# A change to a kernel

A Trainium2 kernel in Tile for eight cores. Each change is traced through the code before it is run; then its result is given, and at the end why.

## The inputs

From the reference program:

~~~python
D_MODEL = 1024
BATCH = 1
SEQ = 512
DEPTH = 2
GRID_W = 64
CTX_LEN = 256
N_HEADS = 16
HEAD_DIM = D_MODEL // N_HEADS
NA_ROWS = 8
NA_COLS = 16
CONV_WIDTH = 3
FFN_HIDDEN = -(-8 * D_MODEL // (3 * 256)) * 256
EPS = 1e-6
NEG_INF = -1e30
kernel_name = "hybrid_conv_natten_prefix_dit"
_drawn_inputs = setup_float32
def setup_float32(seed: int = 0) -> dict:
    key = jax.random.key(0)
    ks = jax.random.split(key, 18)
    D = D_MODEL
    n_conv = (DEPTH + 1) // 2
    n_attn = DEPTH // 2
    def nrm(k, shape):
        return jax.random.normal(k, shape, jnp.float32)
    def lin(k, shape, fan_in, gain=1.0):
        return nrm(k, shape) * (gain * fan_in ** -0.5)
    def norm_gain(k, shape):
        return 1.0 + 0.05 * nrm(k, shape)
    return {
        "x": nrm(ks[0], (BATCH, SEQ, D)),
        "c": nrm(ks[1], (BATCH, D)),
        "ctx": nrm(ks[2], (BATCH, CTX_LEN, D)),
        "c_ctx": nrm(ks[3], (D,)),
        "w_ada": lin(ks[4], (DEPTH, D, 6 * D), D, 0.5),
        "b_ada": 0.02 * nrm(ks[5], (DEPTH, 6 * D)),
        "norm_mix": norm_gain(ks[6], (DEPTH, D)),
        "norm_ffn": norm_gain(ks[7], (DEPTH, D)),
        "conv_w_in": lin(ks[8], (n_conv, D, 3 * D), D),
        "conv_w": lin(ks[9], (n_conv, CONV_WIDTH, D), CONV_WIDTH),
        "conv_w_out": lin(ks[10], (n_conv, D, D), D),
        "attn_w_qkv": lin(ks[11], (n_attn, D, 3 * D), D),
        "attn_q_norm": norm_gain(ks[12], (n_attn, HEAD_DIM)),
        "attn_k_norm": norm_gain(ks[13], (n_attn, HEAD_DIM)),
        "attn_rpb": 0.02 * nrm(ks[14], (n_attn, N_HEADS, 2 * NA_ROWS - 1, 2 * NA_COLS - 1)),
        "attn_w_out": lin(ks[15], (n_attn, D, D), D),
        "ffn_w_in": lin(ks[16], (DEPTH, D, 2 * FFN_HIDDEN), D),
        "ffn_w_out": lin(ks[17], (DEPTH, FFN_HIDDEN, D), FFN_HIDDEN),
    }
def setup_float32(seed=0):
    import zlib
    import numpy as np
    out = dict(_drawn_inputs(seed))
    spreads = {}
    factors = {'ctx': 2.89, 'norm_ffn': 2.809, 'attn_q_norm': 8.0, 'attn_k_norm': 8.0, 'attn_rpb': 200.0}
    for name, (base, spread) in spreads.items():
        noise = np.random.default_rng([zlib.crc32(name.encode()), seed]).standard_normal(out[name].shape)
        drawn = base * np.exp(spread * noise) if base else spread * noise
        out[name] = __import__('jax').numpy.asarray(drawn.astype(out[name].dtype))
    for name, factor in factors.items():
        out[name] = (out[name] * factor).astype(out[name].dtype)
    return out
def setup_inputs():
    return {k: jnp.asarray(v).astype(jnp.bfloat16) for k, v in setup_float32(0).items()}
~~~

## The kernel

This version passes the check below.

~~~python
from concourse import mybir
import concourse.bass as bass
from concourse.masks import make_identity
AF = mybir.ActivationFunctionType
ALU = mybir.AluOpType
AX = mybir.AxisListType
BF = mybir.dt.bfloat16
F32 = mybir.dt.float32
ALL = ("core_a", "core_b", "hbm")
GROUPS = [list(range(8))]
EPS = 1e-6
NEG = -1e30
D = 1024
HID = 2816
HS = HID // 8
def input_shard_spec():
    return {
        "c": (None, ALL),
        "c_ctx": (ALL,),
        "w_ada": (None, ALL, None),
        "conv_w": (None, None, ALL),
        "conv_w_out": (None, None, ALL),
        "attn_rpb": (None, ALL, None, None),
        "attn_w_out": (None, None, ALL),
        "ffn_w_out": (None, ALL, None),
    }
def kernel(tc, ins, outs):
    nc = tc.nc
    out = outs[0]
    from contextlib import ExitStack
    with ExitStack() as es:
        sb = es.enter_context(tc.sbuf_pool(name="sb", bufs=1))
        wk = es.enter_context(tc.sbuf_pool(name="wk", bufs=2))
        pp = es.enter_context(tc.psum_pool(name="pp", bufs=6))
        pa = es.enter_context(tc.psum_pool(name="pa", bufs=2))
        def big():
            return pp.tile([128, 512], F32, name="mm")
        def aux(dt=F32):
            return pa.tile([128, 512 if dt == F32 else 1024], dt, name="aux" if dt == F32 else "auxb", tag="aux")
        def pers(shape, dt, name, tag=None):
            return sb.tile(shape, dt, name=name, tag=tag or name)
        ET = mybir.EngineType
        es.enter_context(tc.manual_schedule(engines={ET.PE, ET.Activation, ET.DVE, ET.Pool, ET.SP}))
        pid_v = nc.vector.partition_id()
        pid_a = nc.scalar.partition_id()
        CH = ["A", "B", "C"]
        PW = 262
        modr0 = pers([128, 8, 32], F32, "modr0")
        modr1 = pers([128, 8, 6], F32, "modr1")
        modr2 = pers([128, 8, 14], F32, "modr2")
        zall = {c: pers([128, 8, 256], BF, "zall" + c) for c in CH}
        h1all = {c: pers([128, 8, PW], BF, "h1all" + c) for c in CH}
        rs0 = {c: pers([128, 8, 256], BF, "rs0" + c) for c in CH}
        h2all = {c: pers([128, 8, PW], BF, "h2all" + c) for c in CH}
        xall = {c: h2all[c][:].rearrange("p r f -> p (r f)")[:, 0:2048].rearrange("p (r k c) -> p r k c", r=8, k=8) for c in CH}
        oall = {"B": zall["A"], "C": zall["B"]}
        h3all = {"B": h1all["A"], "C": h1all["B"]}
        rs1 = {"B": rs0["A"], "C": rs0["B"]}
        fin = {"B": zall["C"], "C": rs0["C"]}
        recvs = [modr0, modr1, modr2] +  [d[c] for d in (zall, h1all, rs0, h2all) for c in CH] + \
                []
        cc = es.enter_context(tc.collective(replica_groups=GROUPS, shared_outs=[t[:] for t in recvs], sems=len(recvs) + 11))
        semi = [0]
        def send(dst, src, **kw):
            s = cc.sems[semi[0]]
            semi[0] += 1
            inc = cc.remote_dma_broadcast_einops(dst, src, remote_sem=s, **kw)
            cc.wait_inc(s, inc, acquire=[dst])
        AG = "R p f -> S p R f"
        A2A = "R p S f -> S p R f"
        SYNC = mybir.DependencyInfo(mybir.DependencyClass.Sync, mybir.DependencyReason.DATA)
        gate_on = [None]
        def gate(ins):
            gate_on[0] = ins
        def load(dst, src):
            i = nc.sync.dma_start(out=dst, in_=src)
            if gate_on[0] is not None:
                tc.add_manual_dep(i.ins, gate_on[0].ins.name, SYNC, reason="dma pacing")
                gate_on[0] = None
            return i
        cT = pers([128, 2], BF, "cT")
        wada = [pers([128, 6144], BF, "wada0", tag="wada")]
        prow = pers([128, 128], BF, "prow")
        prow2 = pers([35, 128], BF, "prow2")
        xtok = pers([96, 1024], BF, "xtok")
        wci = pers([128, 8, 3, 128], BF, "wci")
        xown = pers([128, 6, 128], BF, "xown")
        wco = pers([128, 8, 128], BF, "wco")
        nc.gpsimd.dma_start(out=cT[:, 0:1], in_=ins["c"].rearrange("b k -> k b"))
        nc.gpsimd.dma_start(out=cT[:, 1:2], in_=ins["c_ctx"].rearrange("(k b) -> k b", b=1))
        nc.scalar.preload_act_table_set("natural_log_exp_and_others")
        nc.scalar.dma_start(out=xtok[0:32, :], in_=ins["ctx"][0, bass.ds(pid_a * 32, 32), :])
        nc.scalar.dma_start(out=xtok[32:96, :], in_=ins["x"][0, bass.ds(pid_a * 64, 64), :])
        nc.scalar.dma_start(out=prow[0:96, :], in_=ins["b_ada"].rearrange("l (b c) -> (l b) c", c=128))
        nc.scalar.dma_start(out=prow[96:112, :], in_=ins["norm_mix"].rearrange("l (b c) -> (l b) c", c=128))
        nc.scalar.dma_start(out=prow[112:128, :], in_=ins["norm_ffn"].rearrange("l (b c) -> (l b) c", c=128))
        nc.vector.memset(prow2[:], 0.0)
        def load_wada(l, qs):
            for q in qs:
                load(wada[l][:, 1024 * q:1024 * q + 1024], ins["w_ada"][l, :, 1024 * q:1024 * q + 1024])
        def load_wco(q):
            load(wco[:, 4 * q:4 * q + 4], ins["conv_w_out"][0, 512 * q:512 * q + 512].rearrange("(k p) c -> p k c", p=128))
        def load_wci(j):
            for q in range(2):
                load(wci[:, 4 * q:4 * q + 4, j, :],
                     ins["conv_w_in"][0, 512 * q:512 * q + 512, bass.ds(pid_sp * 128 + j * 1024, 128)].rearrange("(k p) c -> p k c", p=128))
        load_wada(0, (0,))
        pid_sp = nc.sync.partition_id()
        load_wada(0, (1,))
        load_wci(2)
        load_wci(1)
        load(prow2[32:35, :], ins["conv_w"][0])
        load(prow2[0:30, 0:31], ins["attn_rpb"].rearrange("l h a b -> (l h a) b"))
        for i, nm in enumerate(("attn_q_norm", "attn_k_norm")):
            load(prow2[30 + i:31 + i, :].rearrange("o (h d) -> o h d", h=2), ins[nm][:, :].unsqueeze(1).to_broadcast([1, 2, 64]))
        wfi = []
        wfo = []
        def load_wfi(l, qs):
            if len(wfi) <= l:
                wfi.append(pers([128, 8, 2, HS], BF, "wfi%d" % l, tag="wfi"))
            for q in qs:
                for g in range(2):
                    load(wfi[l][:, 2 * q:2 * q + 2, g, :],
                         ins["ffn_w_in"][l, 256 * q:256 * q + 256, bass.ds(pid_sp * HS + g * HID, HS)].rearrange("(k p) c -> p k c", p=128))
        def load_wfo(l):
            wo = pers([128, 3, D], BF, "wfo%d" % l, tag="wfo")
            for k in range(2):
                load(wo[:, k, :], ins["ffn_w_out"][l, 128 * k:128 * k + 128, :])
            load(wo[0:96, 2, :], ins["ffn_w_out"][l, 256:352, :])
            wfo.append(wo)
        ident = pers([128, 128], BF, "ident")
        make_identity(nc, ident[:])
        identf = pers([128, 128], F32, "identf")
        ones = pers([128, 128], BF, "ones")
        nc.vector.memset(ones[:], 1.0)
        epst = pers([128, 1], F32, "epst")
        nc.vector.memset(epst[:], EPS)
        mhalf = pers([128, 4], F32, "mhalf")
        nc.vector.memset(mhalf[:], -0.5)
        bd = pers([128, 128], BF, "bd")
        sc = pers([128, 2], BF, "silc")
        ce = pers([128, 2], F32, "ce")
        nc.scalar.activation(ce[:], cT[:], AF.Exp, scale=-1.0)
        ce2 = pers([128, 2], F32, "ce2")
        nc.vector.tensor_scalar_add(ce2[:], ce[:], 1.0)
        nc.vector.reciprocal(ce2[:], ce2[:])
        nc.vector.tensor_mul(sc[:], cT[:], ce2[:])
        def ada(l, blocks):
            ps = aux()
            for i, b in enumerate(blocks):
                nc.tensor.matmul(ps[:, 2 * i:2 * i + 2], wada[l][:, 128 * b:128 * b + 128], sc[:], start=True, stop=True)
            return ps
        ss = pers([96, 2], F32, "ss")
        jk1 = wk.tile([96, 512], BF, name="jk1", bufs=1)
        jk2 = wk.tile([96, 512], BF, name="jk2", bufs=1)
        nc.scalar.activation(jk1[:], xtok[:, 0:512], AF.Square, accum_out=ss[:, 0:1])
        nc.vector.scalar_tensor_tensor(out=jk2[:], in0=xtok[:, 512:1024], scalar=1.0, in1=xtok[:, 512:1024], op0=ALU.mult, op1=ALU.mult, accum_out=ss[:, 1:2])
        sst = pers([96, 1], F32, "sst")
        nc.vector.tensor_add(sst[:], ss[:, 0:1], ss[:, 1:2])
        lnt = pers([96, 1], F32, "lnt")
        nc.scalar.activation(lnt[:], sst[:], AF.Ln, bias=epst[0:96, :], scale=1.0 / D)
        rst = pers([96, 1], F32, "rst")
        nc.scalar.activation(rst[:], lnt[:], AF.Exp, scale=-0.5)
        ps = ada(0, range(16))
        mp0 = pers([128, 32], F32, "mp0")
        nc.vector.tensor_copy(mp0[:], ps[:, 0:32])
        send(modr0[:], mp0[:], repeat=AG)
        dgx = pers([96, 96], BF, "dgx")
        nc.vector.tensor_scalar_mul(dgx[:], ident[0:96, 0:96], rst[:])
        ptx = [big() for _ in range(2)]
        for k in range(8):
            nc.tensor.matmul(ptx[k // 4][:, 96 * (k % 4):96 * (k % 4) + 96], xtok[:, 128 * k:128 * k + 128], dgx[:], start=True, stop=True)
        xs = pers([128, 3, 8, 32], BF, "xs")
        ptv = [p_[:, 0:384].rearrange("p (k c) -> p k c", c=96) for p_ in ptx]
        nc.vector.tensor_copy(xs[:, 0, 0:4, :], ptv[0][:, :, 0:32])
        gate(nc.scalar.copy(xs[:, 0, 4:8, :], ptv[1][:, :, 0:32]))
        load_wci(0)
        def send_x(t):
            send(xall[CH[t]].rearrange("p r k c -> p r (k c)"), xs[:, t].rearrange("p k c -> p (k c)"), repeat=AG)
        send_x(0)
        psb = aux(BF)
        nc.tensor.transpose(psb[:, 0:128], prow[:], ident[:])
        PB = pers([128, 128], F32, "PB")
        nc.vector.tensor_copy(PB[:], psb[:, 0:128])
        def warm(n):
            w_ = aux()
            for _ in range(n):
                nc.tensor.matmul(w_[:], ones[:], wada[0][:, 0:512], start=True, stop=True)
        warm(5)
        mod0 = pers([128, 16, 2], F32, "mod0")
        nc.vector.tensor_reduce(out=mod0[:].rearrange("p b c -> p (b c)"), in_=modr0[:].rearrange("p r f -> p f r"), axis=AX.X, op=ALU.add)
        nc.vector.tensor_add(mod0[:], mod0[:], PB[:, 0:16].unsqueeze(2).to_broadcast([128, 16, 2]))
        sA = pers([128, 8, 2], F32, "sA")
        nc.vector.scalar_tensor_tensor(out=sA[:], in0=mod0[:, 8:16, :], scalar=1.0, in1=PB[:, 96:104].unsqueeze(2).to_broadcast([128, 8, 2]), op0=ALU.add, op1=ALU.mult)
        for k in range(8):
            src = ptv[k // 4][:, k % 4, 32:96].rearrange("p (t c) -> p t c", c=32)
            if k < 4:
                nc.vector.tensor_scalar(out=xs[:, 1:3, k, :], in0=src, scalar1=sA[:, k, 0:1], scalar2=mod0[:, k, 0:1], op0=ALU.mult, op1=ALU.add)
            else:
                gx = nc.scalar.activation(xs[:, 1:3, k, :], src, AF.Identity, bias=mod0[:, k, 0:1], scale=sA[:, k, 0:1])
        gate(gx)
        load_wada(0, (2, 3, 4))
        load(xown[:, 0:2, :], ins["ctx"][0, :, bass.ds(pid_sp * 128, 128)].rearrange("(t p) c -> p t c", p=128))
        load_wco(0)
        send_x(1)
        send_x(2)
        xa = xall["A"]
        for k in range(8):
            if k % 3 == 2:
                nc.scalar.activation(xa[:, :, k, :], xa[:, :, k, :], AF.Identity, bias=mod0[:, k, 1:2], scale=sA[:, k, 1:2])
            else:
                nc.vector.tensor_scalar(out=xa[:, :, k, :], in0=xa[:, :, k, :], scalar1=sA[:, k, 1:2], scalar2=mod0[:, k, 1:2], op0=ALU.mult, op1=ALU.add)
        J = pers([31, 55], BF, "J")
        nc.gpsimd.memset(J[:], 0.0)
        nc.gpsimd.affine_select(out=J[:], in_=J[:], pattern=[[1, 55]], compare_op=ALU.not_equal, fill=1.0, base=-46, channel_multiplier=1)
        M16 = pers([16, 4, 16], F32, "M16")
        M8 = pers([16, 2, 8], F32, "M8")
        nc.gpsimd.memset(M16[:], 0.0)
        nc.gpsimd.memset(M8[:], 0.0)
        def keep_ge(ap, n, step, base, cm):
            nc.gpsimd.affine_select(out=ap, in_=ap, pattern=[[step, n]], compare_op=ALU.is_ge, fill=NEG, base=base, channel_multiplier=cm)
        keep_ge(M8[:, 0, :], 8, 1, 8, -1)
        keep_ge(M16[:, 0, 8:16], 8, -1, -9, 1)
        keep_ge(M16[:, 1, :], 16, 1, 0, -1)
        keep_ge(M16[:, 2, :], 16, -1, -1, 1)
        keep_ge(M16[:, 3, 0:8], 8, 1, 0, -1)
        keep_ge(M8[:, 1, :], 8, -1, -1, 1)
        def tok_rc(ap):
            return ap.rearrange("p (r c) -> p r c", c=32)
        def tok_cr(ap):
            return ap.rearrange("p (c r) -> p r c", r=8)
        zt = {"A": pers([128, 258], F32, "ztA"), "X": pers([128, 514], F32, "ztX")}
        nc.vector.memset(zt["A"][:, 0:1], 0.0)
        nc.vector.memset(zt["A"][:, 257:258], 0.0)
        nc.vector.memset(zt["X"][:, 0:1], 0.0)
        nc.vector.memset(zt["X"][:, 513:514], 0.0)
        def zview(ch, s):
            if ch == "A":
                return zt["A"][:, s:s + 256].rearrange("p (r c) -> p r c", c=32)
            o = 32 if ch == "C" else 0
            return zt["X"][:, s:s + 512].rearrange("p (r c) -> p r c", c=64)[:, :, o:o + 32]
        def conv_mm(ch, j):
            p_ = big()
            for k in range(8):
                nc.tensor.matmul(p_[:, 0:256], wci[:, k, j, :], xall[ch][:, :, k, :], start=(k == 0), stop=(k == 7))
            return p_
        def conv_cu(ch):
            pu = conv_mm(ch, 2)
            u = wk.tile([128, 256], F32, name="u")
            nc.scalar.copy(u[:], pu[:, 0:256])
            pc = conv_mm(ch, 1)
            nc.vector.tensor_mul(zview(ch, 1), tok_rc(pc[:, 0:256]), tok_rc(u[:]))
        def conv_b(ch):
            a = wk.tile([128, 256], F32, name="za")
            nc.scalar.mul(tok_rc(a[:]), zview(ch, 1), cw[:, 1:2])
            a2 = wk.tile([128, 256], F32, name="za2")
            nc.vector.scalar_tensor_tensor(out=tok_rc(a2[:]), in0=zview(ch, 0), scalar=cw[:, 0:1], in1=tok_rc(a[:]), op0=ALU.mult, op1=ALU.add)
            a3 = wk.tile([128, 256], F32, name="za3")
            nc.vector.scalar_tensor_tensor(out=tok_rc(a3[:]), in0=zview(ch, 2), scalar=cw[:, 2:3], in1=tok_rc(a2[:]), op0=ALU.mult, op1=ALU.add)
            pb = conv_mm(ch, 0)
            zs = pers([128, 256], BF, "zs" + ch)
            o_ = zs[:].rearrange("p (r c) -> p r c", c=32) if ch == "A" else tok_cr(zs[:])
            gate(nc.vector.tensor_mul(o_, tok_rc(pb[:, 0:256]), tok_rc(a3[:])))
            if ch == "A":
                load_wco(1)
                load_wfi(0, (0,))
            elif ch == "B":
                load(xown[:, 2:6, :], ins["x"][0, :, bass.ds(pid_sp * 128, 128)].rearrange("(t p) c -> p t c", p=128))
            gate_on[0] = None
            send(zall[ch][:], zs[:], repeat=AG)
        def norm_a(x1, s_ap, sh_ap, nm):
            pay = pers([128, PW], BF, "pay" + nm)
            sq = wk.tile([128, 256], BF, name="sq")
            nc.scalar.activation(sq[:], x1, AF.Square)
            nc.vector.tensor_scalar_mul(pay[:, 0:256], x1, s_ap)
            nc.vector.tensor_copy(pay[:, 256:257], sh_ap)
            nc.vector.memset(pay[:, 257:258], 0.0)
            return pay, sq
        def norm_b(ps_, dst, after=None):
            pay, sq = ps_
            ps = aux()
            for t in range(2):
                nc.tensor.matmul(ps[:, t:t + 1], sq[:, 128 * t:128 * t + 128], ones[:, 0:1], start=True, stop=True)
            nc.vector.tensor_copy(pay[:, 258:260], ps[:, 0:2])
            g_ = nc.vector.tensor_sub(pay[:, 260:262], ps[:, 0:2], pay[:, 258:260])
            send(dst[:], pay[:], repeat=AG)
            if after:
                gate(g_)
                after()
        def rn_a(all_):
            ms = wk.tile([128, 2], F32, name="ms")
            nc.vector.tensor_reduce(out=ms[:], in_=all_[:, :, 258:262].rearrange("p r (l t) -> p t r l", l=2), axis=AX.XY, op=ALU.add)
            ms2 = wk.tile([128, 2], F32, name="ms2")
            nc.vector.tensor_scalar(out=ms2[:], in0=ms[:], scalar1=1.0 / D, scalar2=EPS, op0=ALU.mult, op1=ALU.add)
            r_ = wk.tile([128, 2], F32, name="r_")
            nc.gpsimd.tensor_tensor(out=r_[:], in0=ms2[:], in1=mhalf[:, 0:2], op=ALU.pow)
            return r_
        def rn_d(r_):
            dd = wk.tile([128, 256], BF, name="dd")
            for t in range(2):
                nc.vector.tensor_scalar_mul(dd[:, 128 * t:128 * t + 128], ident[:], r_[:, t:t + 1])
            return dd
        def rn_b(dd):
            ps = aux()
            nc.tensor.matmul(ps[:, 0:256], ones[:], dd[:], start=True, stop=True)
            rb = wk.tile([128, 256], F32, name="rb")
            nc.scalar.copy(rb[:], ps[:, 0:256])
            return rb
        def own_mod(recv, l, j0, nj):
            m = pers([128, nj, 2], F32, "om%d_%d" % (l, j0))
            nc.vector.tensor_reduce(out=m[:].rearrange("p b c -> p (b c)"), in_=recv[:].rearrange("p r f -> p f r"), axis=AX.X, op=ALU.add)
            n_ = min(nj, 6)
            nc.vector.tensor_add(m[:, 0:n_], m[:, 0:n_], PBo[:, 6 * l + j0:6 * l + j0 + n_].unsqueeze(2).to_broadcast([128, n_, 2]))
            if nj > 6:
                nc.vector.tensor_add(m[:, 6:7], m[:, 6:7], PBo[:, 5:6].unsqueeze(2).to_broadcast([128, 1, 2]))
            return m
        def scaled(m_ap, g_ap, nm):
            s = pers([128, 2], F32, nm)
            nc.vector.scalar_tensor_tensor(out=s[:], in0=m_ap, scalar=1.0, in1=g_ap.to_broadcast([128, 2]), op0=ALU.add, op1=ALU.mult)
            return s
        ada_ps = {}
        def ada_mm(srcs, i0, nm):
            if nm not in ada_ps:
                ada_ps[nm] = aux()
            for i, (w_, b) in enumerate(srcs):
                nc.tensor.matmul(ada_ps[nm][:, 2 * (i0 + i):2 * (i0 + i) + 2], w_[:, 128 * b:128 * b + 128], sc[:], start=True, stop=True)
        def ada_fin(nj, dst, nm):
            mp = pers([128, 8, nj, 2], F32, "mpo" + nm)
            g_ = nc.vector.tensor_copy(mp[:], ada_ps[nm][:, 0:16 * nj].rearrange("p (j s c) -> p s j c", j=nj, s=8))
            send(dst[:], mp[:].rearrange("p s j c -> p s (j c)"), rearrange=A2A)
            return g_
        conv_cu("A")
        psb = aux(BF)
        nc.tensor.transpose(psb[:, 0:35], prow2[:], ident[0:35, 0:35])
        PC = pers([128, 35], F32, "PC")
        nc.vector.tensor_copy(PC[:], psb[:, 0:35])
        cw = PC[:, 32:35]
        conv_b("A")
        conv_cu("B")
        conv_cu("C")
        ada_mm([(wada[0], b) for b in range(16, 40)], 0, "0")
        gate(ada_fin(3, modr1, "0"))
        load_wfi(0, (1,))
        PBo = pers([128, 16], F32, "PBo")
        nc.vector.tensor_copy(PBo[:], PB[:].rearrange("p (g r) -> p g r", r=8)[:, :, bass.ds(pid_v, 1)].rearrange("p g o -> p (g o)"))
        conv_b("B")
        conv_b("C")
        xT = {c: pers([128, 256], F32, "xT" + c) for c in CH}
        pt = aux(BF)
        for t in range(2):
            nc.tensor.transpose(pt[:, 128 * t:128 * t + 128], xown[:, t, :], ident[:])
        nc.scalar.copy(xT["A"][:], pt[:, 0:256])
        def residual_x():
            pt = aux(BF)
            for t in range(4):
                nc.tensor.transpose(pt[:, 128 * t:128 * t + 128], xown[:, 2 + t, :], ident[:])
            for i, ch in enumerate("BC"):
                nc.scalar.copy(tok_cr(xT[ch][:]), pt[:, 0:512].rearrange("p (r c) -> p r c", c=64)[:, :, 32 * i:32 * i + 32])
        om0 = own_mod(modr1, 0, 2, 3)
        w5 = pers([128, 1024], BF, "w5")
        s2_0 = scaled(om0[:, 2, :], PBo[:, 14:15], "s2_0")
        x1 = {}
        def conv_out(ch):
            who = 1 if ch == "A" else 0
            ps = big()
            for k in range(8):
                nc.tensor.matmul(ps[:, 0:256], wco[:, k, :], zall[ch][:, k, :], start=(k == 0), stop=(k == 7))
            x1[ch] = pers([128, 256], F32, "x1" + ch)
            nc.vector.scalar_tensor_tensor(out=x1[ch][:], in0=ps[:, 0:256], scalar=om0[:, 0, who:who + 1], in1=xT[ch][:], op0=ALU.mult, op1=ALU.add)
            return norm_a(x1[ch][:], s2_0[:, who:who + 1], om0[:, 1, who:who + 1], "1" + ch)
        Rb = pers([31, 30], BF, "Rb")
        gG = pers([128, 1], F32, "gG")
        U = pers([16, 40, 30], BF, "U")
        TB = pers([16, 15, 2, 80], BF, "TB")
        SEG = {}
        tb_ops = []
        def u_mm(g):
            d0, nd = ((0, 16), (16, 16), (32, 8))[g]
            pu = aux()
            for i in range(nd):
                d = d0 + i - 8
                s0 = 31 - d
                nc.tensor.matmul(pu[0:16, 30 * i:30 * i + 30], J[:, s0:s0 + 16], Rb[:], start=True, stop=True)
            nc.scalar.copy(U[:, d0:d0 + nd, :].rearrange("p d f -> p (d f)"), pu[0:16, 0:30 * nd])
        o = 0
        for (seg, d, w, M) in ((("0", 0), 0, 8, M8[:, 0, :]), (("0", 1), 8, 16, M16[:, 0, :]), (("i", 0), -8, 16, M16[:, 1, :]),
                               (("i", 1), 8, 16, M16[:, 2, :]), (("3", 0), -8, 16, M16[:, 3, :]), (("3", 1), 8, 8, M8[:, 1, :])):
            SEG[seg] = (o, w)
            for h in range(2):
                tb_ops.append((d, w, M, h, o))
            o += w
        def tb(n):
            for _ in range(n):
                d, w, M, h, o = tb_ops.pop(0)
                uin = U[:, d + 8:d + 8 + w, :].rearrange("p w (h a) -> p h a w", h=2)
                nc.gpsimd.tensor_tensor(out=TB[:, :, h, o:o + w], in0=uin[:, h], in1=M.unsqueeze(1).to_broadcast([16, 15, w]), op=ALU.add)
        wada.append(pers([128, 6144], BF, "wada1", tag="wada"))
        def load_w1a():
            load(w5[:], ins["w_ada"][0, :, 5120:6144])
            load_wada(1, range(6))
        nA = conv_out("A")
        nc.scalar.copy(Rb[:], PC[0:31, 0:30])
        u_mm(0)
        norm_b(nA, h1all["A"], lambda: (load_wfi(0, (2, 3)), load_wfo(0)))
        residual_x()
        u_mm(1)
        nB = conv_out("B")
        u_mm(2)
        nc.vector.memset(bd[:], 0.0)
        nc.vector.memset(bd[0:64, 0:64], 1.0)
        nc.vector.memset(bd[64:128, 64:128], 1.0)
        nc.vector.tensor_copy(identf[:], ident[:])
        nc.vector.scalar_tensor_tensor(out=gG[:], in0=PC[:, 30:31], scalar=0.125, in1=PC[:, 31:32], op0=ALU.mult, op1=ALU.mult)
        norm_b(nB, h1all["B"], lambda: load_w1a())
        nC = conv_out("C")
        nc.scalar.preload_act_table_set("silu_and_others")
        wqkv = pers([128, 8, 3, 128], BF, "wqkv", tag="wqkv")
        wao = pers([128, 8, 128], BF, "wao", tag="wao")
        def load_wqkv():
            for j in (1, 2, 0):
                for q in range(2):
                    load(wqkv[:, 4 * q:4 * q + 4, j, :],
                         ins["attn_w_qkv"][0, 512 * q:512 * q + 512, bass.ds(pid_sp * 128 + j * 1024, 128)].rearrange("(k p) c -> p k c", p=128))
        def load_wao():
            for q in range(2):
                load(wao[:, 4 * q:4 * q + 4], ins["attn_w_out"][0, 512 * q:512 * q + 512].rearrange("(k p) c -> p k c", p=128))
        KT = ((0, 128), (128, 128), (256, 96))
        def ffn(l, all_, dst, hooks, rb=None, late=False):
            def hook(n):
                for f in hooks.get(n, ()):
                    f()
            hid = wk.tile([128, 3, 256], BF, name="hid", bufs=2)
            if rb is None:
                r_ = rn_a(all_)
            else:
                rb = rb()
            for m, (o, n) in enumerate(KT):
                pg, pu = big(), big()
                for ks in ((range(4), range(4, 6), range(6, 8)) if late and m == 0 else (range(8),)):
                    for p_, g in ((pg, 0), (pu, 1)):
                        for k in ks:
                            nc.tensor.matmul(p_[0:n, 0:257], wfi[l][:, k, g, o:o + n], all_[:, k, 0:257], start=(k == 0), stop=(k == 7))
                if rb is None:
                    rb = rn_b(rn_d(r_))
                bg = wk.tile([128, 2], F32, name="bg", bufs=4)
                nc.vector.tensor_copy(bg[0:n, 0:1], pg[0:n, 256:257])
                tg = wk.tile([128, 256], F32, name="tg")
                nc.vector.tensor_mul(tg[0:n, :], pg[0:n, 0:256], rb[0:n, :])
                sg = wk.tile([128, 256], F32, name="sg")
                nc.scalar.activation(sg[0:n, :], tg[0:n, :], AF.Silu, bias=bg[0:n, 0:1])
                nc.vector.tensor_copy(bg[0:n, 1:2], pu[0:n, 256:257])
                tu = wk.tile([128, 256], F32, name="tu")
                nc.vector.tensor_mul(tu[0:n, :], pu[0:n, 0:256], rb[0:n, :])
                nc.vector.scalar_tensor_tensor(out=hid[0:n, m, :], in0=tu[0:n, :], scalar=bg[0:n, 1:2], in1=sg[0:n, :], op0=ALU.add, op1=ALU.mult)
                hook("m%d" % m)
            part = wk.tile([128, 8, 256], BF, name="part", bufs=2)
            pso = {}
            def o_mm(mp, mm, ks):
                if mp not in pso:
                    pso[mp] = big()
                m = 2 * mp + mm
                for k in ks:
                    n = KT[k][1]
                    nc.tensor.matmul(pso[mp][:, 256 * mm:256 * mm + 256], wfo[l][0:n, k, 128 * m:128 * m + 128], hid[0:n, k, :], start=(k == 0), stop=(k == 2))
            def o_ev(mp):
                eng = nc.scalar.copy if mp % 2 == 0 else nc.vector.tensor_copy
                return eng(part[:, 2 * mp:2 * mp + 2, :].rearrange("p a f -> p (a f)"), pso[mp][:])
            for mp in range(4):
                o_mm(mp, 0, (0, 1))
            for mp in range(4):
                o_mm(mp, 0, (2,))
                o_mm(mp, 1, (0, 1, 2))
                g_ = o_ev(mp)
                hook("o%d" % mp)
            send(dst[:], part[:], rearrange=A2A)
            gate(g_)
            hook("end")
            gate_on[0] = None
        def ffn_sum(rs, g_ap, xin, xout):
            ps = big()
            for r in range(8):
                nc.tensor.matmul(ps[:, 0:256], ident[:], rs[:, r, :], start=(r == 0), stop=(r == 7))
            nc.vector.scalar_tensor_tensor(out=xout, in0=ps[:, 0:256], scalar=g_ap, in1=xin, op0=ALU.mult, op1=ALU.add)
        x2 = {c: pers([128, 256], F32, "x2" + c) for c in CH}
        m1 = {}
        nrm = {}
        def sum2_a(ch):
            who = 1 if ch == "A" else 0
            ffn_sum(rs0[ch], m1["om"][:, 6, who:who + 1], x1[ch][:], x2[ch][:])
            nrm["2" + ch] = norm_a(x2[ch][:], m1["s1"][:, who:who + 1], m1["om"][:, 0, who:who + 1], "2" + ch)
        def sum2_b(ch):
            norm_b(nrm["2" + ch], h2all[ch], load_ffn1 if ch == "C" else None)
        def load_ffn1():
            load_wfi(1, range(4))
            load_wfo(1)
        def mods1():
            om = m1["om"] = own_mod(modr2, 1, 0, 7)
            m1["s1"] = scaled(om[:, 1, :], PBo[:, 13:14], "s1_1")
            m1["s2"] = scaled(om[:, 4, :], PBo[:, 15:16], "s2_1")
        rn = {}
        def pre_a(nm, all_):
            return lambda: rn.__setitem__(nm, rn_a(all_))
        def pre_d(nm):
            return lambda: rn.__setitem__(nm, rn_d(rn[nm]))
        def pre_b(nm):
            return lambda: rn.__setitem__(nm, rn_b(rn[nm]))
        a1 = [(wada[1], b) for b in range(48)] + [(w5, b) for b in range(8)]
        a1o = list(range(56))
        def ada1(lo, hi):
            return lambda: ada_mm(a1[lo:hi], lo, "1")
        ffn(0, h1all["A"], rs0["A"], {"m0": [lambda: norm_b(nC, h1all["C"]), lambda: tb(2)],
                                      "m1": [pre_a("1B", h1all["B"]), lambda: tb(2)],
                                      "m2": [pre_d("1B"), ada1(48, 56), ada1(0, 8), pre_b("1B")],
                                      "o0": [ada1(8, 24)], "o1": [ada1(24, 40), lambda: tb(2)], "o2": [ada1(40, 48)], "o3": [lambda: ada_fin(7, modr2, "1")], "end": [load_wqkv]}, late=True)
        ffn(0, h1all["B"], rs0["B"], {"m0": [lambda: tb(2), pre_a("1C", h1all["C"])], "m1": [mods1, lambda: sum2_a("A"), lambda: tb(2)],
                                      "m2": [pre_d("1C"), lambda: sum2_b("A"), pre_b("1C"), lambda: tb(2)], "end": [load_wao]}, rb=lambda: rn["1B"])
        Bias = pers([128, 8, 2, 80], BF, "Bias")
        for r in range(8):
            nc.sync.dma_start(out=Bias[16 * r:16 * r + 16, :, :, :], in_=TB[:, 7 - r:15 - r, :, :])
        ffn(0, h1all["C"], rs0["C"], {"m0": [pre_a("A", h2all["A"])], "m1": [lambda: sum2_a("B"), pre_d("A")], "m2": [lambda: sum2_b("B"), pre_b("A")]}, rb=lambda: rn["1C"])
        nc.scalar.preload_act_table_set("natural_log_exp_and_others")
        qn = pers([128, 512], BF, "qn")
        kn = pers([128, 512], BF, "kn")
        knc = pers([128, 256], BF, "knc")
        vT = pers([128, 512], BF, "vT")
        vTc = pers([128, 256], BF, "vTc")
        OFF = {"A": 0, "B": 0, "C": 256}
        pj = {}
        rbs = {}
        tt = {}
        sqq = {}
        def q_mm(ch, j):
            ps = pj[j] = big()
            for k in range(8):
                nc.tensor.matmul(ps[:, 0:257], wqkv[:, k, j, :], h2all[ch][:, k, 0:257], start=(k == 0), stop=(k == 7))
        def q_t(ch, j):
            ps = pj[j]
            rb = rbs[ch]
            bq = wk.tile([128, 1], F32, name="bq", bufs=6)
            nc.vector.tensor_copy(bq[:], ps[:, 256:257])
            t = wk.tile([128, 256], F32, name="qt", bufs=4)
            nc.vector.tensor_mul(t[:], ps[:, 0:256], rb[:])
            if j == 2:
                dst = vTc[:] if ch == "A" else vT[:, OFF[ch]:OFF[ch] + 256]
                nc.vector.tensor_scalar_add(dst, t[:], bq[:])
                return
            sq = wk.tile([128, 256], BF, name="sqq", bufs=3)
            nc.scalar.activation(sq[:], t[:], AF.Square, bias=bq[:])
            tt[j] = (t, bq, sq)
            if j == 0:
                tt["q2"] = wk.tile([128, 256], F32, name="qt2", bufs=1)
                nc.vector.tensor_scalar(out=tt["q2"][:], in0=t[:], scalar1=bq[:], scalar2=gG[:, 0:1], op0=ALU.add, op1=ALU.mult)
        rqs = {}
        def q_n1(ch, j):
            p2 = aux()
            nc.tensor.matmul(p2[:, 0:256], bd[:], tt[j][2][:], start=True, stop=True)
            ln = wk.tile([128, 256], F32, name="ln")
            nc.scalar.activation(ln[:], p2[:, 0:256], AF.Ln, bias=epst[:], scale=1.0 / 64)
            rq = rqs[j] = wk.tile([128, 256], F32, name="rq")
            nc.scalar.activation(rq[:], ln[:], AF.Exp, scale=-0.5)
        def q_n2(ch, j):
            off = OFF[ch]
            t, bq, _ = tt[j]
            r_ = rqs[j]
            if j == 1:
                dst = knc[:] if ch == "A" else kn[:, off:off + 256]
                nc.vector.scalar_tensor_tensor(out=dst, in0=t[:], scalar=bq[:], in1=r_[:], op0=ALU.add, op1=ALU.mult)
            else:
                nc.vector.tensor_mul(qn[:, off:off + 256].rearrange("p (j r c) -> p j r c", j=2, r=8),
                                     tt["q2"][:].rearrange("p (j c r) -> p j r c", j=2, r=8), r_[:].rearrange("p (j c r) -> p j r c", j=2, r=8))
        V = pers([128, 7, 128], BF, "V")
        BLK = ((0, 64), (64, 128), (192, 128), (320, 128), (448, 64))
        def v_blk(bs):
            pt = aux(BF)
            for i, b in enumerate(bs):
                o, n = BLK[b] if b < 5 else (128 * (b - 5), 128)
                nc.tensor.transpose(pt[0:n, 128 * i:128 * i + 128], (vT if b < 5 else vTc)[:, o:o + n], ident[:])
            for i, b in enumerate(bs):
                n = BLK[b][1] if b < 5 else 128
                nc.vector.tensor_copy(V[0:n, b, :], pt[0:n, 128 * i:128 * i + 128])
        opay = {c: pers([128, 256], BF, "opay" + c) for c in "BC"}
        st = {}
        def att_s(j, h):
            hs = slice(64 * h, 64 * h + 64)
            ps = big()
            off = 0
            offs = []
            lq = qn[hs, 128 * j:128 * j + 128]
            nc.tensor.matmul(ps[:, 0:256], lq, knc[hs, :], start=True, stop=True)
            offs = [(0, 128, 5), (128, 128, 6)]
            off = 256
            for bi in ((1, 0) if j == 0 else (0, 1)):
                b = j + bi
                c0, n = BLK[b]
                so, sw = SEG[("0ii3"[j], bi)]
                nc.tensor.matmul(ps[:, off:off + n], lq, kn[hs, c0:c0 + n], start=True, stop=False)
                nc.tensor.matmul(ps[:, off:off + n], ident[:], Bias[:, :, h, so:so + sw].rearrange("p r w -> p w r"), start=False, stop=True)
                offs.append((off, n, b))
                off += n
            nm = wk.tile([128, 1], F32, name="nm", bufs=4)
            nc.vector.tensor_reduce(out=nm[:], in_=ps[:, 0:off], axis=AX.X, op=ALU.max, negate=True)
            st[j, h] = (ps, nm, offs, off)
        def att_e(j, h):
            ps, nm, offs, nt = st[j, h]
            P = wk.tile([128, 512], BF, name="P", bufs=4)
            sm = wk.tile([128, 1], F32, name="sm", bufs=4)
            nc.scalar.activation(P[:, 0:nt], ps[:, 0:nt], AF.Exp, bias=nm[:], accum_out=sm[:])
            st[j, h] = (P, sm, offs)
        def att_t(j, h, eng=0):
            P, sm, offs = st[j, h]
            pT = pp.tile([128, 1024], BF, name="pT", tag="mm")
            for i, (o, n, b) in enumerate(offs):
                nc.tensor.transpose(pT[0:n, 128 * i:128 * i + 128], P[:, o:o + n], ident[:])
            PT = wk.tile([128, 512], BF, name="PT", bufs=3)
            cp = nc.vector.tensor_copy if eng else nc.scalar.copy
            if offs[3][1] == 128:
                cp(PT[:], pT[:, 0:512])
            else:
                cp(PT[:, 0:384], pT[:, 0:384])
                cp(PT[0:64, 384:512], pT[0:64, 384:512])
            st[j, h] = (PT, sm, offs)
        po = {}
        def att_o(j, h):
            hs = slice(64 * h, 64 * h + 64)
            PT, sm, offs = st[j, h]
            if h == 0:
                po[j] = (big(), wk.tile([128, 128], BF, name="ob"))
            pq, ob = po[j]
            for i, (o, n, b) in enumerate(offs):
                nc.tensor.matmul(pq[:, hs], PT[0:n, 128 * i:128 * i + 128], V[0:n, b, hs], start=(i == 0), stop=(i == 3))
            rc = wk.tile([128, 1], F32, name="rc", bufs=4)
            nc.vector.reciprocal(rc[:], sm[:])
            nc.vector.tensor_scalar_mul(ob[:, hs], pq[:, hs], rc[:])
        def att_f(j):
            ob = po[j][1]
            pf = aux(BF)
            nc.tensor.transpose(pf[:, 0:128], ob[:], ident[:])
            c = "BC"[j // 2]
            nc.vector.tensor_copy(opay[c][:, 128 * (j % 2):128 * (j % 2) + 128].rearrange("p (c r) -> p r c", r=8),
                                  pf[:, 0:128].rearrange("p (r c) -> p r c", c=16))
            if j % 2 == 1:
                send(oall[c][:], opay[c][:], repeat=AG)
        rbs["A"] = rn["A"]
        q_mm("A", 1)
        q_mm("A", 2)
        q_t("A", 1)
        pre_a("B", h2all["B"])()
        q_t("A", 2)
        q_mm("B", 1)
        q_n1("A", 1)
        pre_d("B")()
        q_mm("B", 0)
        rbs["B"] = rn_b(rn["B"])
        q_n2("A", 1)
        q_t("B", 1)
        sum2_a("C")
        q_t("B", 0)
        q_mm("B", 2)
        q_n1("B", 1)
        sum2_b("C")
        q_n1("B", 0)
        q_t("B", 2)
        q_n2("B", 1)
        q_n2("B", 0)
        v_blk((5, 6))
        v_blk((0, 1))
        att_s(0, 0)
        att_s(0, 1)
        att_e(0, 0)
        att_e(0, 1)
        pre_a("C", h2all["C"])()
        q_mm("C", 1)
        att_t(0, 0)
        pre_d("C")()
        q_mm("C", 2)
        rbs["C"] = rn_b(rn["C"])
        att_t(0, 1)
        q_t("C", 1)
        att_o(0, 0)
        q_n1("C", 1)
        q_t("C", 2)
        q_mm("C", 0)
        att_o(0, 1)
        att_f(0)
        q_n2("C", 1)
        v_blk((2, 3, 4))
        x3 = {}
        def attn_out(c):
            ps = big()
            for k in range(8):
                nc.tensor.matmul(ps[:, 0:256], wao[:, k, :], oall[c][:, k, :], start=(k == 0), stop=(k == 7))
            x3[c] = pers([128, 256], F32, "x3" + c)
            nc.vector.scalar_tensor_tensor(out=x3[c][:], in0=ps[:, 0:256], scalar=m1["om"][:, 2, 0:1], in1=x2[c][:], op0=ALU.mult, op1=ALU.add)
            nrm["3" + c] = norm_a(x3[c][:], m1["s2"][:, 0:1], m1["om"][:, 3, 0:1], "3" + c)
        order = [(j, h) for j in range(1, 4) for h in range(2)]
        n_it = len(order)
        att_s(*order[0])
        att_s(*order[1])
        att_e(*order[0])
        q_t("C", 0)
        att_e(*order[1])
        q_n1("C", 0)
        q_n2("C", 0)
        for i in range(n_it + 1):
            if i + 2 < n_it:
                att_s(*order[i + 2])
            if i < n_it:
                att_t(*order[i], eng=(i % 3 == 2))
            if i + 2 < n_it:
                att_e(*order[i + 2])
            if i == 5:
                attn_out("B")
            if i >= 1:
                att_o(*order[i - 1])
                if order[i - 1][1] == 1:
                    att_f(order[i - 1][0])
        norm_b(nrm["3B"], h3all["B"])
        nc.scalar.preload_act_table_set("silu_and_others")
        x4 = {c: pers([128, 256], F32, "x4" + c) for c in "BC"}
        og = out[0].rearrange("(r c) d -> c r d", c=64)
        def fin_a(c):
            ffn_sum(rs1[c], m1["om"][:, 5, 0:1], x3[c][:], x4[c][:])
        def fin_b(c):
            i = "BC".index(c)
            pt = aux()
            for t in range(2):
                nc.tensor.transpose(pt[:, 128 * t:128 * t + 128], x4[c][:, 128 * t:128 * t + 128], identf[:])
            fp = pers([128, 2, 128], BF, "fp" + c)
            nc.vector.tensor_copy(fp[:].rearrange("p t f -> p (t f)"), pt[:, 0:256])
            fv = fin[c][:].rearrange("p r f -> p (r f)").rearrange("p (t r f) -> p t r f", t=2, r=8)
            send(fv, fp[:], repeat="R p t f -> S p t R f")
            for t in range(2):
                for hf in range(2):
                    eng = nc.sync if t == 0 or c == "B" else nc.scalar
                    eng.dma_start(out=og[32 * i + 16 * t + 8 * hf:32 * i + 16 * t + 8 * hf + 8], in_=fv[64 * hf:64 * hf + 64, t].rearrange("p r f -> p (r f)"))
        ffn(1, h3all["B"], rs1["B"], {"m1": [lambda: attn_out("C")], "m2": [lambda: norm_b(nrm["3C"], h3all["C"])], "o2": [pre_a("3C", h3all["C"])], "o3": [pre_d("3C"), pre_b("3C")]})
        ffn(1, h3all["C"], rs1["C"], rb=lambda: rn["3C"], hooks={"m1": [lambda: fin_a("B")], "m2": [lambda: fin_b("B")]})
        fin_a("C")
        fin_b("C")
~~~

## The check

Each version is built for the chip and then run in the instruction-level simulator with its race detector on. The run must end, and the outputs must be finite and agree with the reference within bounds. A version can fail by a data race, a semaphore race, a deadlock, NaN or inf, wrong values, a read of memory that it has not written, or a refusal by the build. The simulator fills memory that was never written with NaN and refuses most reads of bytes that still belong to an earlier tile. Tile gives a tile its slot at its first write; tiles of one tag take their slots in the order in which the code first writes them, while other ready work may be reordered; a deadlock over slots is found when the kernel is built.

## Change 1, to the kernel above

~~~diff
--- before.py
+++ after.py
@@ -182,11 +182,11 @@
         nc.tensor.transpose(psb[:, 0:128], prow[:], ident[:])
         PB = pers([128, 128], F32, "PB")
         nc.vector.tensor_copy(PB[:], psb[:, 0:128])
-        def warm(n):
+        def warm(n, src=None):
             w_ = aux()
             for _ in range(n):
-                nc.tensor.matmul(w_[:], ones[:], wada[0][:, 0:512], start=True, stop=True)
-        warm(5)
+                nc.tensor.matmul(w_[:], ones[:], src if src is not None else wci[:].rearrange("p k j c -> p (k j c)")[:, 0:512], start=True, stop=True)
+        warm(5, wada[0][:, 0:512])
         mod0 = pers([128, 16, 2], F32, "mod0")
         nc.vector.tensor_reduce(out=mod0[:].rearrange("p b c -> p (b c)"), in_=modr0[:].rearrange("p r f -> p f r"), axis=AX.X, op=ALU.add)
         nc.vector.tensor_add(mod0[:], mod0[:], PB[:, 0:16].unsqueeze(2).to_broadcast([128, 16, 2]))
@@ -337,13 +337,16 @@
         cw = PC[:, 32:35]
         conv_b("A")
         conv_cu("B")
-        conv_cu("C")
         ada_mm([(wada[0], b) for b in range(16, 40)], 0, "0")
         gate(ada_fin(3, modr1, "0"))
         load_wfi(0, (1,))
+        conv_cu("C")
         PBo = pers([128, 16], F32, "PBo")
         nc.vector.tensor_copy(PBo[:], PB[:].rearrange("p (g r) -> p g r", r=8)[:, :, bass.ds(pid_v, 1)].rearrange("p g o -> p (g o)"))
         conv_b("B")
+        om0 = own_mod(modr1, 0, 2, 3)
+        w5 = pers([128, 1024], BF, "w5")
+        s2_0 = scaled(om0[:, 2, :], PBo[:, 14:15], "s2_0")
         conv_b("C")
         xT = {c: pers([128, 256], F32, "xT" + c) for c in CH}
         pt = aux(BF)
@@ -356,9 +359,6 @@
                 nc.tensor.transpose(pt[:, 128 * t:128 * t + 128], xown[:, 2 + t, :], ident[:])
             for i, ch in enumerate("BC"):
                 nc.scalar.copy(tok_cr(xT[ch][:]), pt[:, 0:512].rearrange("p (r c) -> p r c", c=64)[:, :, 32 * i:32 * i + 32])
-        om0 = own_mod(modr1, 0, 2, 3)
-        w5 = pers([128, 1024], BF, "w5")
-        s2_0 = scaled(om0[:, 2, :], PBo[:, 14:15], "s2_0")
         x1 = {}
         def conv_out(ch):
             who = 1 if ch == "A" else 0
@@ -376,7 +376,7 @@
         tb_ops = []
         def u_mm(g):
             d0, nd = ((0, 16), (16, 16), (32, 8))[g]
-            pu = aux()
+            pu = big()
             for i in range(nd):
                 d = d0 + i - 8
                 s0 = 31 - d
@@ -398,21 +398,22 @@
         def load_w1a():
             load(w5[:], ins["w_ada"][0, :, 5120:6144])
             load_wada(1, range(6))
+        nc.scalar.copy(Rb[:], PC[0:31, 0:30])
         nA = conv_out("A")
-        nc.scalar.copy(Rb[:], PC[0:31, 0:30])
         u_mm(0)
+        u_mm(1)
+        residual_x()
         norm_b(nA, h1all["A"], lambda: (load_wfi(0, (2, 3)), load_wfo(0)))
-        residual_x()
-        u_mm(1)
+        u_mm(2)
+        warm(2)
         nB = conv_out("B")
-        u_mm(2)
         nc.vector.memset(bd[:], 0.0)
         nc.vector.memset(bd[0:64, 0:64], 1.0)
         nc.vector.memset(bd[64:128, 64:128], 1.0)
         nc.vector.tensor_copy(identf[:], ident[:])
         nc.vector.scalar_tensor_tensor(out=gG[:], in0=PC[:, 30:31], scalar=0.125, in1=PC[:, 31:32], op0=ALU.mult, op1=ALU.mult)
+        nC = conv_out("C")
         norm_b(nB, h1all["B"], lambda: load_w1a())
-        nC = conv_out("C")
         nc.scalar.preload_act_table_set("silu_and_others")
         wqkv = pers([128, 8, 3, 128], BF, "wqkv", tag="wqkv")
         wao = pers([128, 8, 128], BF, "wao", tag="wao")
@@ -508,12 +509,12 @@
         a1o = list(range(56))
         def ada1(lo, hi):
             return lambda: ada_mm(a1[lo:hi], lo, "1")
-        ffn(0, h1all["A"], rs0["A"], {"m0": [lambda: norm_b(nC, h1all["C"]), lambda: tb(2)],
-                                      "m1": [pre_a("1B", h1all["B"]), lambda: tb(2)],
-                                      "m2": [pre_d("1B"), ada1(48, 56), ada1(0, 8), pre_b("1B")],
+        ffn(0, h1all["A"], rs0["A"], {"m0": [lambda: norm_b(nC, h1all["C"]), pre_a("1B", h1all["B"]), lambda: tb(2)],
+                                      "m1": [pre_d("1B"), lambda: tb(2)],
+                                      "m2": [pre_b("1B"), ada1(48, 56), ada1(0, 8)],
                                       "o0": [ada1(8, 24)], "o1": [ada1(24, 40), lambda: tb(2)], "o2": [ada1(40, 48)], "o3": [lambda: ada_fin(7, modr2, "1")], "end": [load_wqkv]}, late=True)
-        ffn(0, h1all["B"], rs0["B"], {"m0": [lambda: tb(2), pre_a("1C", h1all["C"])], "m1": [mods1, lambda: sum2_a("A"), lambda: tb(2)],
-                                      "m2": [pre_d("1C"), lambda: sum2_b("A"), pre_b("1C"), lambda: tb(2)], "end": [load_wao]}, rb=lambda: rn["1B"])
+        ffn(0, h1all["B"], rs0["B"], {"m0": [lambda: tb(2), pre_a("1C", h1all["C"])], "m1": [pre_d("1C"), mods1, lambda: sum2_a("A"), lambda: tb(2)],
+                                      "m2": [pre_b("1C"), lambda: sum2_b("A"), lambda: tb(2)], "end": [load_wao]}, rb=lambda: rn["1B"])
         Bias = pers([128, 8, 2, 80], BF, "Bias")
         for r in range(8):
             nc.sync.dma_start(out=Bias[16 * r:16 * r + 16, :, :, :], in_=TB[:, 7 - r:15 - r, :, :])
@@ -658,32 +659,37 @@
         q_mm("B", 2)
         q_n1("B", 1)
         sum2_b("C")
+        warm(4)
         q_n1("B", 0)
         q_t("B", 2)
+        v_blk((5, 6))
+        warm(2)
         q_n2("B", 1)
         q_n2("B", 0)
-        v_blk((5, 6))
         v_blk((0, 1))
         att_s(0, 0)
         att_s(0, 1)
         att_e(0, 0)
         att_e(0, 1)
         pre_a("C", h2all["C"])()
+        warm(2)
         q_mm("C", 1)
         att_t(0, 0)
         pre_d("C")()
+        rbs["C"] = rn_b(rn["C"])
         q_mm("C", 2)
-        rbs["C"] = rn_b(rn["C"])
+        q_t("C", 1)
         att_t(0, 1)
-        q_t("C", 1)
+        q_n1("C", 1)
         att_o(0, 0)
-        q_n1("C", 1)
+        q_mm("C", 0)
         q_t("C", 2)
-        q_mm("C", 0)
+        q_n2("C", 1)
+        q_t("C", 0)
         att_o(0, 1)
+        q_n1("C", 0)
+        v_blk((2, 3, 4))
         att_f(0)
-        q_n2("C", 1)
-        v_blk((2, 3, 4))
         x3 = {}
         def attn_out(c):
             ps = big()
@@ -695,13 +701,11 @@
         order = [(j, h) for j in range(1, 4) for h in range(2)]
         n_it = len(order)
         att_s(*order[0])
+        att_e(*order[0])
+        q_n2("C", 0)
         att_s(*order[1])
-        att_e(*order[0])
-        q_t("C", 0)
         att_e(*order[1])
-        q_n1("C", 0)
-        q_n2("C", 0)
-        for i in range(n_it + 1):
+        for i in range(n_it + 2):
             if i + 2 < n_it:
                 att_s(*order[i + 2])
             if i < n_it:
@@ -710,11 +714,13 @@
                 att_e(*order[i + 2])
             if i == 5:
                 attn_out("B")
-            if i >= 1:
+            if 1 <= i <= n_it:
                 att_o(*order[i - 1])
-                if order[i - 1][1] == 1:
-                    att_f(order[i - 1][0])
-        norm_b(nrm["3B"], h3all["B"])
+            if i == n_it:
+                norm_b(nrm["3B"], h3all["B"])
+            if i in (3, 5, 7):
+                att_f(order[i - 2][0])
+        warm(10)
         nc.scalar.preload_act_table_set("silu_and_others")
         x4 = {c: pers([128, 256], F32, "x4" + c) for c in "BC"}
         og = out[0].rearrange("(r c) d -> c r d", c=64)
~~~

### Trace

1. The hunks, in order.
 - `warm` gains `src`. The default is the first 512 columns of flattened `wci`, and it writes one `aux` tile.
 - `conv_cu("C")` moves behind `ada_mm`/`ada_fin` "0" and its gated load. `om0`, `w5`, `s2_0` move between `conv_b("B")` and `conv_b("C")`.
 - `u_mm` takes `big()` (tag mm, 6 slots) instead of `aux()` (2 slots).
 - The `Rb` copy, `u_mm(1)`, `residual_x`, `u_mm(2)`, `norm_b(nA)` and `conv_out("C")` are reordered, and `warm(2)` is added.
 - In the ffn hooks, `pre_a`/`pre_d`/`pre_b` for 1B and `pre_d`/`pre_b` for 1C move.
 - In attention, `q_t`, `q_n1`, `q_n2`, `v_blk`, `rn_b`, `att_f` move and several `warm` calls appear. The loop has `n_it + 2` trips, and `norm_b(nrm["3B"])` goes inside it.

2. `warm`: is the default operand legal and written? `wci` is [128,8,3,128], so the flat view has 3072 columns and 0:512 covers k=0 with j=0..2, plus k=1, j=0. `load_wci(2)`, `load_wci(1)` and `load_wci(0)` are all issued before the first default call. All have q=0 covering k 0..3. The tag "wci" has one tile, so nothing replaces it. The output is 512 fp32 columns, one bank, as the Trainium skill's PSUM page requires of one matmul. Would a late read of `wada[0]` have blocked `wada1`, which shares tag "wada"? The only call that names `wada[0]` is the early `warm(5, wada[0][:, 0:512])`, ahead of `load_w1a`. No late reader of wada0 exists.

3. `conv_cu("C")` later: does `conv_b("B")` read C's columns unwritten? `zview("B", 2)` is `zt["X"]` shifted by two, so its last column is C's first. `conv_cu("C")` is still written before `conv_b("B")`, and its `tensor_mul` into `zview("C", 1)` precedes on the vector engine. `ada_ps["0"]` holds one aux slot only until `ada_fin`, and `conv_cu` uses `big` only. Gate: `gate(ada_fin(...))` is consumed by the first `load` of `load_wfi(0, (1,))`, so the later gate in `conv_b("B")` starts clean.

4. `own_mod(modr1, 0, 2, 3)` before `conv_b("C")`: can the vector engine wait for a message that needs it? The send of modr1 is written in `ada_fin`, before this read, on every core, so no core needs its own later vector work to send it. `PBo` is copied just ahead, before `conv_b("B")`. `w5` is only named here, and its write stays in `load_w1a`.

5. `u_mm` in `big`: widest use is 30*16 = 480 columns, inside 512. `Rb` is written by `nc.scalar.copy(Rb[:], PC[0:31, 0:30])` before `u_mm(0)`. U ranges 0:16, 16:32, 32:40 are unchanged. The tiles ps A, pu0, pu1, pu2, ps B, ps C fill six slots, and each is emptied by an instruction written before the seventh tile of the tag. `tb` first reads U in ffn hook m0, after all three.

6. `residual_x` before `norm_b(nA)`: it needs `xown[:, 2:6]`, loaded behind `conv_b("B")`'s gate and ahead of `load_wfi(0, (2, 3))` on the sync queue. That later load waits for nA's subtraction, which does not delay xown. `xT["B"]` and `xT["C"]` are filled before both `conv_out` calls.

7. `nC = conv_out("C")` before `norm_b(nB)`: tag `sq` has 2 slots. nA takes 0, nB takes 1, nC takes 0 again. Slot 0's reader is `norm_b(nA)`, now before both `conv_out("B")` and `conv_out("C")`. Two live tiles in two slots; the next, "2A", takes slot 1 after `norm_b(nB)`.

8. Hooks. `pre_a("1B")` at m0 reads h1all B, whose send precedes ffn A. Tag `r_`: A slot 0, 1B slot 1, 1C slot 0 after A's `rn_d`. Tag `dd`: A 0, 1B 1 (read by `pre_b` at m2), 1C 0. Tag `rb`: A 0, 1B 1, 1C 0, each old tile's last reader being written earlier. In m2 `pre_b("1B")` now takes and frees an aux before `ada1` holds one until o3, so two slots serve. `tb(2)` still appears six times for 12 entries.

9. Attention inputs, by hand. `att_s(1,0)` uses blocks 1 and 2; block 2 is columns 192..319, needing C's keys, and `q_n2("C", 1)` stands before it. `v_blk((2, 3, 4))` reads vT from 192 up, after `q_t("C", 2)`. `att_s(2,0)`, in trip 0, needs `qn[:, 256:384]`; `q_n2("C", 0)` precedes the loop. `v_blk((5, 6))` needs vTc from `q_t("A", 2)`, earlier. `rn_b(rn["C"])` follows `pre_d("C")`.

10. Attention pools. `qt` (4): A1,A2,B1,B0,B2,C1,C2,C0; the readers of A1,A2,B1,B0 are all written before `q_t("C", 0)`, B0's in `q_t("B", 0)` itself. `qt2` (1): `q_t("C", 0)` follows `q_n2("B", 0)`. `rq` (2): A1,B1,B0,C1,C0; each third tile follows the `q_n2` of the first. `sqq` (3): C0 replaces B1, read in `q_n1("B", 1)`. `rb`: C replaces A, read by `q_t("A", ...)`. Tag mm, from `q_mm("A", 1)` as 1: 13 is pq for j=0, 14 is `q_mm("C", 0)`, 15 and 16 are the scores of j=1. 14 replaces 8, freed by `att_e(0,1)`; 13 is freed by `att_o(0,1)`, written before 19.

11. The loop. Trip 0: scores for (2,0), `att_t(1,0)`, `att_e(2,0)`. Trip 3: `att_o(2,0)`, then `att_f(1)`, which sends oall B. Does `ob` (2 slots) jam, since `att_o(2,0)` opens j=2 before `att_f(1)`? j=2 takes j=0's slot, freed by `att_f(0)` before the loop. Trip 5: `attn_out("B")` reads oall B, sent in trip 3; `att_o(3,0)` takes j=1's slot, freed in trip 3; then `att_f(2)`. Trip 6: `att_o(3,1)` and `norm_b(nrm["3B"])`, set in trip 5. Trip 7: only `att_f(3)`, index `order[5]`; the other branches are guarded.

12. h3all B (= h1all A) is now sent before oall C. Could a peer still be reading h1all A? The send depends on oall B from every core, each written after that core's ffn(0, A). The send count stays 26 against 15 + 11 semaphores. `attn_out("C")` is in the later ffn and follows the oall C send.

13. Weighing. Every dependency found points backward in the written order, so no slot cycle arises; no operand is new beyond the `wci` view. The riskiest new access is the delayed `att_f` with two `ob` slots, closed by `att_f(0)` before the loop and `att_f(1)` in trip 3. The early h3all B write into h1all A is closed by `attn_out("B")`'s need of every core's oall B. The forecast is a pass.

Verdict before the run: it passes the check (chance of passing: 88 in 100).

### Result

The version passed the check.

## Why change 1 passed

A near version deadlocked:

~~~text
concourse.bass_interp.DeadlockException: Deadlock detected!
Tile wada1_482 (needed by I-619, InstDMACopy from kernel.py::76) is waiting for a slot of tag 'wada' of pool 'sb' (bufs=1); all of that tag's slots are held by wada0_131.
If the tiles on a line above must be live at the same time, raise bufs= for their tag or give some of them another tag.
Core 0, ins I-620, InstDMACopy from kernel.py::76 deadlocked waiting for instruction I-619, InstDMACopy from kernel.py::76 to start in instruction I-620
Core 0, ins I-621, InstDMACopy from kernel.py::76 deadlocked waiting for instruction I-620, InstDMACopy from kernel.py::76 to start in instruction I-621
[cut]
~~~

From that version to this one:

~~~diff
--- before.py
+++ after.py
@@ -183,9 +183,9 @@
         PB = pers([128, 128], F32, "PB")
         nc.vector.tensor_copy(PB[:], psb[:, 0:128])
-        def warm(n):
+        def warm(n, src=None):
             w_ = aux()
             for _ in range(n):
-                nc.tensor.matmul(w_[:], ones[:], wada[0][:, 0:512], start=True, stop=True)
-        warm(5)
+                nc.tensor.matmul(w_[:], ones[:], src if src is not None else wci[:].rearrange("p k j c -> p (k j c)")[:, 0:512], start=True, stop=True)
+        warm(5, wada[0][:, 0:512])
         mod0 = pers([128, 16, 2], F32, "mod0")
         nc.vector.tensor_reduce(out=mod0[:].rearrange("p b c -> p (b c)"), in_=modr0[:].rearrange("p r f -> p f r"), axis=AX.X, op=ALU.add)
~~~

The easiest place to break was the helper `warm`, whose old body read `wada[0][:, 0:512]`. `wada1` shares tag "wada" in pool `sb` (bufs=1) with `wada0`, so its first write, the first copy of `load_wada(1, range(6))` inside `load_w1a`, must wait until every reader of `wada0` is finished.

The change adds `warm` calls after `load_w1a` has run, for instance `warm(4)` behind `sum2_b("C")`. With the old body each of these is another reader of `wada0`. The late matmuls are written on TensorE behind those of `ada1`, which read `wada1` itself, and behind the attention products, which need `wqkv`, loaded on the sync queue after `wada1`; so the slot cannot free. The near version's message says this: `wada1_482` waits for a slot "held by wada0_131", and the copies behind it wait in turn. The message names the tile, not the reader; but the two versions differ only in what `warm` reads, so the late `warm` calls are the holders.

Here the default source is the flattened `wci`, whose tag has a single tile, fully loaded before the first default call. Of the `warm` calls only the early `warm(5, wada[0][:, 0:512])` still reads `wada0`, ahead of `load_w1a`. The rule on the slot comes from the message.

The trace in hindsight. The forecast was right. Step 2 decided it: it asked whether a late read of `wada[0]` would block `wada1` and found that none of the `warm` calls makes one.

One sentence of step 2 is false as written: "The only call that names `wada[0]` is the early `warm(5, wada[0][:, 0:512])`". It is true of the `warm` calls alone, for `ada_mm([(wada[0], b) for b in range(16, 40)], 0, "0")` names it too, after the early `warm(5, ...)`. That call also stands before `load_w1a`, so the step's finding, "No late reader of wada0 exists", holds.

Step 7's count of the `sq` slots holds on recount: `norm_b(nA)` is written before `conv_out("B")` and `conv_out("C")`, and the tile of "2A" comes after `norm_b(nB)`.

The result settles the slot doubts of steps 5 to 11 for the build and the simulator; the chip is not run.

To carry over. When a helper that reads a tile is called at new, later places, check whether that tile's tag has one slot and a successor whose first write is coded before those calls.
